# A change to a kernel

A Trainium2 kernel in Tile. Each change is traced through the code before it is run; then its result is given, and at the end why.

## The inputs

From the reference program:

~~~python
D_MODEL = 1024
BATCH = 1
SEQ = 1024
DEPTH = 1
DEC_BATCH = 1
DEC_SEQ = 32
PAST_LEN = 512
CHUNK = 64
HEAD_DIM = 64
N_HEADS_A = 8
BAND_CHUNKS_A = 8
REACH_A = BAND_CHUNKS_A * CHUNK
REL_CLIP_A = 128
N_HEADS_B = 8
N_KV_B = 2
GROUP_B = N_HEADS_B // N_KV_B
WINDOW_B = 128
BAND_CHUNKS_B = WINDOW_B // CHUNK
REACH_B = BAND_CHUNKS_B * CHUNK
N_BUCKETS = 32
T5_MAX_DIST = 128
WIDTH_A = N_HEADS_A * HEAD_DIM
WIDTH_B = N_HEADS_B * HEAD_DIM
KV_WIDTH_B = N_KV_B * HEAD_DIM
MIX_WIDTH = WIDTH_A + WIDTH_B
IN_WIDTH = 3 * WIDTH_A + WIDTH_B + 2 * KV_WIDTH_B
SPLITS = (WIDTH_A, 2 * WIDTH_A, 3 * WIDTH_A, 3 * WIDTH_A + WIDTH_B, 3 * WIDTH_A + WIDTH_B + KV_WIDTH_B)
D_FF = 2816
N_MOD = 9
FFN_RES = 0.5
EPS = 1e-6
SCALE = HEAD_DIM ** -0.5
NEG_INF = -1e30
kernel_name = "hybrid_streaming_encoder_step"
_drawn_inputs = setup_inputs
def setup_inputs(seed: int = 0) -> dict:
    key = jax.random.key(seed)
    ks = iter(jax.random.split(key, 32))
    def nrm(shape, s):
        return jax.random.normal(next(ks), shape, jnp.float32) * s
    la, lb = min(REACH_A, PAST_LEN), min(REACH_B, PAST_LEN)
    return {
        "x_prompt": nrm((BATCH, SEQ, D_MODEL), 1.0),
        "x_sample": nrm((DEC_BATCH, DEC_SEQ, D_MODEL), 1.0),
        "cache_a_k": nrm((DEPTH, DEC_BATCH, la, N_HEADS_A, HEAD_DIM), 1.0),
        "cache_a_v": nrm((DEPTH, DEC_BATCH, la, N_HEADS_A, HEAD_DIM), 1.0),
        "cache_b_k": nrm((DEPTH, DEC_BATCH, lb, N_KV_B, HEAD_DIM), 1.0),
        "cache_b_v": nrm((DEPTH, DEC_BATCH, lb, N_KV_B, HEAD_DIM), 1.0),
        "c_prompt": nrm((BATCH, D_MODEL), 1.0),
        "c_sample": nrm((DEC_BATCH, D_MODEL), 1.0),
        "w_mod": nrm((DEPTH, D_MODEL, N_MOD * D_MODEL), D_MODEL ** -0.5),
        "b_mod": nrm((DEPTH, N_MOD * D_MODEL), 0.02),
        "norm_gains": 1.0 + nrm((DEPTH, 6, D_MODEL), 0.05),
        "w1_gate": nrm((DEPTH, D_MODEL, D_FF), D_MODEL ** -0.5),
        "w1_up": nrm((DEPTH, D_MODEL, D_FF), D_MODEL ** -0.5),
        "w1_down": nrm((DEPTH, D_FF, D_MODEL), D_FF ** -0.5),
        "w_in": nrm((DEPTH, D_MODEL, IN_WIDTH), D_MODEL ** -0.5),
        "w_out": nrm((DEPTH, MIX_WIDTH, D_MODEL), MIX_WIDTH ** -0.5),
        "group_gains": 1.0 + nrm((DEPTH, MIX_WIDTH), 0.05),
        "rel_bias_a": nrm((DEPTH, N_HEADS_A, 2 * REL_CLIP_A + 1), 0.2),
        "t5_bias_table": nrm((N_HEADS_B, N_BUCKETS), 0.2),
        "sinks_b": nrm((DEPTH, N_HEADS_B), 1.0),
        "w2_gate": nrm((DEPTH, D_MODEL, D_FF), D_MODEL ** -0.5),
        "w2_up": nrm((DEPTH, D_MODEL, D_FF), D_MODEL ** -0.5),
        "w2_down": nrm((DEPTH, D_FF, D_MODEL), D_FF ** -0.5),
    }
def setup_inputs(seed=0):
    import zlib
    import numpy as np
    out = dict(_drawn_inputs(seed))
    spreads = {}
    factors = {'sinks_b': 8.0}
    for name, (base, spread) in spreads.items():
        noise = np.random.default_rng([zlib.crc32(name.encode()), seed]).standard_normal(out[name].shape)
        drawn = base * np.exp(spread * noise) if base else spread * noise
        out[name] = __import__('jax').numpy.asarray(drawn.astype(out[name].dtype))
    for name, factor in factors.items():
        out[name] = (out[name] * factor).astype(out[name].dtype)
    return out
~~~

## The kernel

This version passes the check below. Parts that the changes do not touch are left out, as marked.

~~~python
from contextlib import ExitStack
import concourse.bass as bass
import concourse.tile as tile
from concourse import mybir
from concourse._compat import with_exitstack
F32 = mybir.dt.float32
F32R = mybir.dt.float32r
I32 = mybir.dt.int32
AF = mybir.ActivationFunctionType
OP = mybir.AluOpType
AX = mybir.AxisListType
PSUM = bass.MemoryType.PSUM
DRAM = bass.MemoryType.DRAM
D = 1024
KT = D // 128
DFF = 2816
NF = DFF // 128
SEQ = 1024
# ... lines 19 to 22 left out
NEG = -1e30
TB = [(0, 384), (384, 384), (768, 288)]
SEGS = [[(0, 384, 0)], [(0, 384, 0)], [(0, 256, 0), (256, 288, 1)]]
T5_RANGES = [(-255, -91, 15), (-90, -64, 14), (-63, -46, 13), (-45, -32, 12), (-31, -23, 11),
             (-22, -16, 10), (-15, -12, 9), (-11, -8, 8), (-7, -7, 7), (-6, -6, 6), (-5, -5, 5),
# ... lines 28 to 34 stand in the diff
POOL_ADDS = (1, 2)
GN1 = 55
SC = (1, 3)
SCB = 1
JN = (1, 3)
# ... lines 40 to 45 left out
GNP = (0,)
PB = (1, 1, 1)
XFIRST = True
XAT = 99
INORDER = True
# ... lines 51 to 64 stand in the diff
KB = 0
SPLIT = "vav"
LEAD_B = 2
MANUAL = False
WAIT = 3
# ... lines 70 to 75 stand in the diff
@with_exitstack
def encoder_step(ctx: ExitStack, tc, x_prompt, x_sample, cache_a_k, cache_a_v, cache_b_k, cache_b_v,
                 c_prompt, c_sample, w_mod, b_mod, norm_gains, w1_gate, w1_up, w1_down, w_in, w_out,
                 group_gains, rel_bias_a, t5_bias_table, sinks_b, w2_gate, w2_up, w2_down,
                 y_prompt, y_sample, nak_p, nav_p, nbk_p, nbv_p, nak_s, nav_s, nbk_s, nbv_s):
    nc = tc.nc
    te, ve, ae, ge, dma = nc.tensor, nc.vector, nc.scalar, nc.gpsimd, nc.sync
    consts = ctx.enter_context(tc.tile_pool(name="consts", bufs=1))
    upool = ctx.enter_context(tc.tile_pool(name="upool", bufs=1))
    hpool = ctx.enter_context(tc.tile_pool(name="hpool", bufs=5))
    small = ctx.enter_context(tc.tile_pool(name="small", bufs=4))
    ps2 = ctx.enter_context(tc.tile_pool(name="ps2", bufs=2, space=PSUM))
# ... lines 88 to 90 left out
    phase, pools = ctx.enter_context(ExitStack()), {}
    def open_pools(name, **sizes):
        phase.close()
        pools.clear()
        for tag, bufs in sizes.items():
            pools[tag] = phase.enter_context(tc.tile_pool(name=name + tag, bufs=bufs, reuse_waits="tile"))
    def t_tile(tag, shape, name, dt=F32):
        return pools[tag].tile(shape, dt, name=name, tag=tag)
    def u_tile(tb, name, dt):
        if tb < 2:
            return upool.tile([128, KT, 384], dt, name=name, tag="u", bufs=6)
        return upool.tile([128, KT, 288], dt, name=name, tag="v", bufs=3)
    def g_tile(shape, name, dt=F32):
        return t_tile("g", shape, name, dt)
    def h_tile(shape, name, dt=F32):
        return hpool.tile(shape, dt, name=name, tag="h")
    def s_tile(shape, name, dt=F32):
        return t_tile("s", shape, name, dt)
    def p2(name, shape=(128, 2, 512)):
        return ps2.tile(list(shape), F32, name=name, tag="p2")
    def pc(name, shape=(128, 512)):
        return psc.tile(list(shape), F32, name=name, tag="pc")
    def p1(name, shape=(128, 512)):
        return ps1.tile(list(shape), F32, name=name, tag="p1")
# ... lines 115 to 117 left out
        in_order.enter_context(tc.manual_schedule(engines={mybir.EngineType.SP}))
    def load_x(tb):
        t0, w = TB[tb]
        n = w // 128
        if tb < 2:
            X = upool.tile([128, 3, D], F32, name="X", tag="u", bufs=6)
        else:
            X = upool.tile([128, 2, D], F32, name="X2", tag="v", bufs=3)
# ... lines 126 to 135 left out
    ge.iota(jp, pattern=[[1, 128]], base=0, channel_multiplier=-1)
    ident = consts.tile([128, 128], F32, name="ident")
    ve.tensor_scalar(ident, jp, 0.0, None, op0=OP.is_equal)
    ones = consts.tile([128, 1], F32, name="ones")
# ... lines 140 to 156 left out
    modT = consts.tile([128, 2, 72], F32, name="modT")
# ... lines 158 to 161 left out
    def mod_chunk(n):
        raws, k = [], 0
        for tag, nk in MODS[n]:
            r = t_tile(tag, [128, nk, 512], "wm")
# ... lines 166 to 171 left out
        pm = p1("pm")
        for kk in range(2):
# ... lines 174 to 179 left out
        pt = p1("pmt", (128, 4, 128))
# ... lines 181 to 183 left out
        ve.tensor_reduce(modT[:, :, cs], pt.rearrange("p b (g j) -> p j b g", g=4)[:, 0:2],
                         axis=AX.X, op=OP.add)
        coefs(4 * n, 4 * n + 4)
    def coefs(first, last):
        for seg in range(first // 8, (last + 7) // 8):
            lo, hi = max(first, 8 * seg), min(last, 8 * seg + 8)
            cs, ks, n = slice(lo, hi), slice(lo - 8 * seg, hi - 8 * seg), hi - lo
            ve.tensor_tensor(modT[:, :, cs], modT[:, :, cs],
                             cst[:, None, cs].to_broadcast([128, 2, n]), op=OP.add)
            sub, kind = divmod(seg, 3)
            if kind == 1:
                ve.scalar_tensor_tensor(acoef[:, sub, :, ks], modT[:, :, cs], 1.0,
                                        gain(2 * sub)[:, None, ks].to_broadcast([128, 2, n]),
                                        op0=OP.add, op1=OP.mult)
            elif kind == 2:
# ... lines 199 to 233 stand in the diff
        dma.dma_start(ta, rel_bias_a[0])
        ua = s_tile([8, 384], "ua")
        ve.memset(ua[:, 0:128], 0.0)
        ve.tensor_scalar(ua[:, 128:384], ta[:, 0:256], ta[:, 0:1], None, op0=OP.subtract)
        tt = s_tile([8, 32], "tt")
        dma.dma_start(tt, t5_bias_table)
        yield
        ubt = s_tile([8, 384], "ubt")
        for lo, hi, b in T5_RANGES:
            ve.tensor_copy(ubt[:, lo + 255:hi + 256], tt[:, b:b + 1].to_broadcast([8, hi - lo + 1]))
        ve.memset(ubt[:, 383:384], 0.0)
        rows = {}
        for kind, u in (("A", ua), ("B", ubt)):
            rows[kind] = dram.tile([8, 384], F32, name="rows_" + kind)
            dma.dma_start(rows[kind], u)
            ub[kind] = dram.tile([8, 128, 384], F32, name="skew_" + kind)
        yield
        for kind in "BA":
            for h in range(8):
                yield
                dma.dma_start(ub[kind][h], rows[kind][h:h + 1, :].to_broadcast([128, 384]))
                yield
        sk = consts.tile([128, 8], F32, name="sk")
        dma.dma_start(sk, bass.AP(tensor=sinks_b.tensor, offset=sinks_b.offset, ap=[[0, 128], [1, 8]]))
        sks = consts.tile([64, 4], F32, name="sks")
        for h in range(2):
            dma.dma_start(sks[32 * h:32 * h + 32], bass.AP(tensor=sinks_b.tensor, offset=sinks_b.offset + h,
                                                          ap=[[0, 32], [2, 4]]))
        nsk = consts.tile([128, 8], F32, name="nsk")
        ve.tensor_scalar(nsk, sk, -1.0, None, op0=OP.mult)
        ub["sk"], ub["sks"], ub["nsk"] = sk, sks, nsk
# ... lines 265 to 268 left out
        dma.dma_start(b, bass.AP(tensor=t.tensor, offset=off, ap=[[383, 128], [128 * 384, 2], [1, 256]]))
# ... lines 270 to 306 left out
        for _ in range(3):
# ... lines 308 to 313 left out
    def sumsq(src, kts, w, bank, ends, fold=True):
# ... lines 315 to 317 left out
        behind = []
        def add_up(sq, first, last):
            halves = (0,) if fold else (0, 1)
# ... lines 321 to 324 left out
        acc, first = None, True
        for c in range(n):
# ... lines 327 to 329 left out
            if fold:
# ... lines 331 to 335 left out
                acc = sq
            if behind:
                add_up(*behind.pop())
            if c in ends or not fold:
                behind.append((sq, first, c == n - 1))
                acc, first = None, False
# ... lines 342 to 357 left out
    def mean_rstd(src, kts, w, scale, ends, bank=None):
        bank = bank or pc
        pss = yield from sumsq(src, kts, w, bank, ends)
        y = rstd_cols(pss, w, scale)
        for _ in range(waits[0]):
            yield
        pr = bank("pr")
        for j, (c0, m) in enumerate(token_cols(w)):
            te.matmul(pr[:, c0:c0 + m], y[:m, j:j + 1].to_broadcast([m, 128]), ident[:m, :m], start=True, stop=True)
        yield
        return pr
    def norm_h(x, tb, j, H, ahead=0):
# ... lines 370 to 376 stand in the diff
        else:
            vs = [u_tile(tb, name, F32R) for name in ("h_hi", "h_lo")]
            hi, lo = [[v[:, k, :] for k in range(KT)] for v in vs]
            H[tb] = hi, lo, None
        def scaled(c, gated):
            n = h_tile([128, 2, 384], "n")
# ... lines 383 to 395 left out
        for c in range(KT // 2):
            n = ns[c] if ns else scaled(c, True)
            yield
            for q in range(2):
                k = 2 * c + q
                for a, b, st in SEGS[tb]:
                    sh = modT[:, st, 24 * j + k:24 * j + k + 1]
                    z = n[:, q, a:b]
                    if ns:
                        ac = acoef[:, j, st, k:k + 1]
                        ae.activation(hi[k][:, a:b], z, AF.Identity, bias=sh, scale=ac)
                        ve.tensor_scalar(z, z, ac, sh, op0=OP.mult, op1=OP.add)
# ... lines 408 to 414 stand in the diff
                            ge.tensor_tensor(lo[k][:, a:b], z, hi[k][:, a:b], op=OP.subtract)
            yield
    xs_dram = [[dram.tile([128, KT, TB[tb][1]], F32, name=f"xs{i}{tb}") for tb in range(3)] for i in range(3)]
    def resid(f, tb, j):
        w = TB[tb][1]
        r = yield from mean_rstd(f, range(KT), w, 1.0 / D, JR)
        for c in range(KT // 2):
            s = slice(2 * c, 2 * c + 2)
            x = h_tile([128, 2, 384], "xr")
            dma.dma_start(x[:, :, :w], xs_dram[j][tb][:, s, :])
# ... lines 425 to 435 left out
    def step(n):
        for _ in range(n):
            while side:
                turn[0] += 1
                i = turn[0] % min(ABREAST, len(side))
                try:
                    next(side[i])
                    break
                except StopIteration:
                    side.pop(i)
# ... lines 446 to 448 left out
    done = set()
    def begin(key, gen, first=False):
        side.insert(0 if first else len(side), marked(key, gen))
    def marked(key, gen):
        yield from gen
        done.add(key)
    def need(key):
        while key not in done:
            step(1)
    def between(f, tb, j, H):
# ... lines 459 to 468 stand in the diff
            self.r = []
            for d in range(2):
                r = t_tile("r", [128, 4, 256], "raw")
                dma.dma_start(r, wm[0, 512 * d:512 * d + 512, 256 * gi:256 * gi + 256]
                              .rearrange("(k p) n -> p k n", p=128))
                self.r.append(r)
            self.a = {f"A{f + 1}{d + 1}": self.r[d][:, :, 128 * f:128 * f + 128] for f in range(2) for d in range(2)}
            self.done, self.places = {}, []
        def of(self, name):
            a = self.a
            if name not in a:
                x, y, op = {"S1": ("A21", "A22", OP.add), "S2": ("S1", "A11", OP.subtract),
                            "S3": ("A11", "A21", OP.subtract), "S4": ("A12", "S2", OP.subtract)}[name]
                x, y = self.of(x), self.of(y)
# ... lines 483 to 510 stand in the diff
            for q, (a, b) in enumerate(((0, 0), (0, 1), (1, 0))):
                te.matmul(ps, w[a][:, k, :], x[b][k], start=first and k == 0 and q == 0,
                          stop=last and k == n - 1 and q == 2, skip_group_check=True)
    def combos(H, out, tags):
        def u(tag, name):
            if tag == "ux":
                return pools["ux"].tile([128, 2, 4, 384], F32R, name=name, tag="ux")
            return upool.tile([128, 2, 4, 384], F32R, name=name, tag="u", bufs=6)
        t = {}
        tags = dict(tags)
# ... lines 521 to 538 stand in the diff
            cut("T3", s, z11)
            ve.tensor_tensor(z10, z10, z00, op=OP.subtract)
            yield
            cut("T1", s, z10)
            ve.tensor_tensor(z00, z00, z11, op=OP.add)
            yield
            cut("T2", s, z00)
# ... lines 546 to 553 stand in the diff
            cut("T4", s, z01)
            yield
        for name in t:
            out[name] = [[t[name][:, e, k, :] for k in range(4)] for e in range(2)]
    def rounds(key):
        both, n = (0, 1, 2), NF // 2
        if key == "h3":
# ... lines 561 to 575 stand in the diff
            stages += [(r, "g"), *held, (r, "u"), (r, "d")]
        def load(i):
            if i >= len(stages) or stages[i] in loaded:
                return
# ... lines 580 to 603 stand in the diff
                if (r, f, tb) not in sl:
                    sl[r, f, tb] = s_tile([128, 384], "sl")[:, :w]
                ae.activation(sl[r, f, tb], src, AF.Silu)
                return
            v = sl[r, f, tb]
# ... lines 609 to 646 stand in the diff
                if what == "g":
                    sl[r, f, tb] = v[name]
# ... lines 649 to 668 stand in the diff
                elif name == "S3":
                    plus(v["s"], "b", "s")
                    plus(temp("c", 1, 1), "d", "s")
                    made(r, what, 1, 1, v["c"])
# ... lines 673 to 685 stand in the diff
            if mp == 0:
                owns[tb] = tb not in begun
                begun.add(tb)
                if owns[tb]:
                    F[tb] = facc(tb)
                if r == final[tb]:
                    if key_out != "y" or tb == 1:
                        finish()
                    owns[tb, "own"] = marked((key_out, tb), after(tb))
            ps = p2("dn")
            for s in range(2):
                k = 2 * mp + s
                for q in range(2):
                    g, (h, l) = gs[r, q, tb], m.w[q, k // 4]
                    te.matmul(ps[:, s, :w], h[:, k % 4, :], g[:, 0, :w], start=q == 0, stop=False)
                    te.matmul(ps[:, s, :w], h[:, k % 4, :], g[:, 1, :w], start=False, stop=False)
                    te.matmul(ps[:, s, :w], l[:, k % 4, :], g[:, 0, :w], start=False, stop=q == 1)
            o = F[tb][:, 2 * mp:2 * mp + 2, :]
            if owns[tb]:
                ae.activation(o, ps[:, :, :w], AF.Copy)
            else:
# ... lines 707 to 713 stand in the diff
        yield
        load(1)
# ... lines 716 to 766 stand in the diff
    XT, H1 = [None] * 3, [None] * 3
    def transpose_x(tb, X, xs):
        xt = XT[tb] = u_tile(tb, "xt", F32)
        for i, (t, c0, n) in enumerate(token_tiles(tb)):
            src = xs if t == SEQ else X[:, i, :]
            pt = p2("pt", (128, KT, 128))
            for k in range(KT):
                te.transpose(pt[:, k, :n], src[:n, 128 * k:128 * k + 128], ident[:n, :n])
            for hf in range(2):
                (ae.copy if hf else ve.tensor_copy)(xt[:, 4 * hf:4 * hf + 4, c0:c0 + n], pt[:, 4 * hf:4 * hf + 4, :n])
            yield
    def start(tb):
        if tb not in XIN:
            XIN[tb] = load_x(tb)
        yield from transpose_x(tb, *XIN[tb])
        yield from norm_h(XT[tb], tb, 0, H1, 0 if tb else 4)
        if tb == 2:
            for t in range(3):
# ... lines 785 to 797 stand in the diff
            next(first)
        elif o == "n":
            for said in first:
                if said == "ahead":
                    break
        elif o == "w":
            next(ffn1)
        elif o == "y":
# ... lines 806 to 809 left out
    for tb in range(3):
        begin(("h1", tb), start(tb) if tb else first)
    for _ in ffn1:
        pass
    def v_proj(ws, vt, vs):
        def piece(t, c0, n):
            tb = next(b for b in range(3) if t < sum(TB[b]) or b == 2)
            ps = p1("pv")
            hi, lo, _ = H2[tb]
            for k in range(KT):
                wt, kk = ws[k // 4], k % 4
# ... lines 821 to 829 left out
    def qk_proj(w, dst, dst_s, scale):
        def piece(tb):
            t0, wd = TB[tb]
            hi, lo, _ = H2[tb]
            ps = p1("pq")
# ... lines 835 to 845 left out
        for _ in gen:
# ... lines 847 to 870 left out
    class TileA:
        def __init__(self, p, i):
            self.p, self.i = p, i
            self.k0 = max(0, i - 4)
            self.L = (i + 1 - self.k0) * 128
            self.P, self.PT = [None, None], [None, None]
# ... lines 877 to 883 left out
        def qk(self, h):
            p, i, k0, L = self.p, self.i, self.k0, self.L
            KQ = kqa[p][0]
# ... lines 887 to 925 left out
        def __init__(self, p, i):
            self.p, self.i = p, i
            self.k0 = max(0, i - 1)
            self.nt = i + 1 - self.k0
# ... lines 930 to 985 left out
        def __init__(self, kind, p):
            self.kind, self.p = kind, p
            self.Lc = PAST if kind == "A" else WIN_B
# ... lines 989 to 1057 left out
        piece = start_qb(p, w)
        for tb in range(3):
# ... lines 1060 to 1074 left out
        piece = start_va(g, ws)
        for tb in range(3):
# ... lines 1077 to 1084 left out
    def flow_ka(p, w):
        KQ = t_tile("w", [128, 2, 1024], "KQ", F32)
        KQs = pools["m"].tile([128, 2, DEC], F32, name="KQs", bufs=3)
        kqa[p] = (KQ, KQs)
        piece = qk_proj(w, KQ[:, 0, :], KQs[:, 0, :], 1.0)
        for tb in range(3):
# ... lines 1091 to 1093 left out
        piece = qk_proj(w, KQ[:, 1, :], KQs[:, 1, :], 0.125)
        for tb in range(3):
# ... lines 1096 to 1115 left out
            prep[kind, p] = {"bias": bias, "bias_s": bias_tiles(kind, p, bias)}
# ... lines 1117 to 1121 left out
        bias = aux[:, 0].rearrange("p (h a) b -> p h (a b)", h=2)
        kc = t_tile("r", [128, 512], "kc", F32)
        prep[kind, p] = {"bias": bias, "bias_s": bias_tiles(kind, p, bias), "kc": kc, "cv": cv}
# ... lines 1125 to 1174 left out
    for tb in range(3):
# ... lines 1176 to 1197 left out
    tiles, opens = [], {}
# ... lines 1199 to 1201 left out
        tiles += [(TileB if kind == "B" else TileA)(p, i) for i in range(8)]
    for _, p, i in sorted((i + LAG * (p - 2) + (0 if i < 0 else 0), p, i) for p in (2, 3) for i in range(-1, 8)):
        if i < 0:
            opens[len(tiles)] = [("A", p)]
        tiles.append(TileA(p, i) if i >= 0 else TileS("A", p))
    whole = [max(n for n, t in enumerate(tiles) if isinstance(t, TileA) and t.i // 3 == tb) for tb in range(3)]
    ready = set()
    def flow(units):
        loaded = [primed.pop() if primed else units[0][1]()]
        for i, (key, load, run_) in enumerate(units):
# ... lines 1212 to 1250 left out
        tb, m = outs.pop(0)
# ... lines 1252 to 1259 left out
        ps = p1("wo")
# ... lines 1261 to 1280 left out
        for key in opens.get(n, []):
            while key not in ready:
                budget -= next(now, 0)
        while preps and n in opens:
# ... lines 1285 to 1294 left out
    todo = []
    for t in range(N):
        at = max(-1, t - lead(t))
# ... lines 1298 to 1307 left out
    with tc.manual_schedule(engines={mybir.EngineType.PE}) if MANUAL else ExitStack():
# ... lines 1309 to 1349 left out
    F3 = [None] * 3
    XP = {}
    def tokens_first(tb):
        xp = upool.tile([128, 3, KT, 128], F32, name="xp", tag="u", bufs=6)
        for i, (t, c0, n) in enumerate(token_tiles(tb)):
            xt = XP[tb, i] = xp[:, i]
            xr = t_tile("r", [128, KT, 128], "raw", F32)
            dma.dma_start(xr[:, :, :n], xs_dram[2][tb][:, :, c0:c0 + n])
            yield
            for hf in range(2):
                pt = p1("px", (128, 4, 128))
                for k in range(4):
                    te.transpose(pt[:n, k, :], xr[:, 4 * hf + k, :n], ident)
                ae.activation(xt[:n, 4 * hf:4 * hf + 4], pt[:n], AF.Copy)
                yield
    def finale(tb):
# ... lines 1366 to 1375 left out
        for i, (t, c0, n) in enumerate(token_tiles(tb)):
            xt = XP[tb, i]
            for k0 in (0, 4):
                pt = p1("py", (128, 4, 128))
                for k in range(4):
                    te.transpose(pt[:n, k, :], f[:, k0 + k, c0:c0 + n], ident)
                o = xt[:n, k0:k0 + 4]
                ve.scalar_tensor_tensor(o, pt[:n], y[:n, i:i + 1], o, op0=OP.mult, op1=OP.add)
                yield
# ... lines 1385 to 1400 stand in the diff
        "w_mod", "b_mod", "norm_gains", "w1_gate", "w1_up", "w1_down", "w_in", "w_out", "group_gains",
        "rel_bias_a", "t5_bias_table", "sinks_b", "w2_gate", "w2_up", "w2_down"]
_OUTS = [(1, 1024, 1024), (1, 32, 1024), (1, 1, 512, 8, 64), (1, 1, 512, 8, 64), (1, 1, 128, 2, 64),
         (1, 1, 128, 2, 64), (1, 1, 32, 8, 64), (1, 1, 32, 8, 64), (1, 1, 32, 2, 64), (1, 1, 32, 2, 64)]
def kernel(**inputs):
# ... lines 1406 to 1408 left out
    from concourse.bass_utils import run_bass_kernel_spmd as _run
    nc = _bacc.Bacc("TRN2", target_bir_lowering=False, num_devices=1, dynamic_dma_scratch_size=1024)
    arrays, args = {}, []
    for name in _INS:
        a = _np.ascontiguousarray(inputs[name])
        arrays[f"in_{name}_dram"] = a
        args.append(nc.dram_tensor(f"in_{name}_dram", a.shape, mybir.dt.from_np(a.dtype), kind="ExternalInput").ap())
    for i, shape in enumerate(_OUTS):
        args.append(nc.dram_tensor(f"out_{i}_dram", shape, F32, kind="ExternalOutput").ap())
# ... lines 1418 to 1421 left out
~~~

## The check

Each version is built for the chip and then run in the instruction-level simulator with its race detector on. The run must end, and the outputs must be finite and agree with the reference within bounds. A version can fail by a data race, a semaphore race, a deadlock, NaN or inf, wrong values, a read of memory that it has not written, or a refusal by the build. The simulator fills memory that was never written with NaN and refuses most reads of bytes that still belong to an earlier tile. Tile gives a tile its slot at its first write; tiles of one tag take their slots in the order in which the code first writes them, while other ready work may be reordered; a deadlock over slots is found when the kernel is built. The race detector takes semaphore waits and drains, with what follows from them, as order. Queue order serves between TensorE's matmuls and transposes, except in the row-tile case below; on another engine it does not order a compute instruction's write after an earlier compute instruction's read, whatever the distance. It also counts as data races, when nothing orders them, two engines on one PSUM bank and 32-partition quadrant, reads included; two matmuls from different row tiles of one tiling mode into one bank and quadrant; and two Pool instructions in which different Q7 cores both read or both write the same 16 partitions, the cores being counted from each operand's start partition. A wait on an engine's compute instruction covers its earlier compute instructions. Most reads of SBUF or PSUM bytes last written under another tensor's name are refused, padding included.

## Change 1, to the kernel above

~~~diff
--- before.py
+++ after.py
@@ -28,7 +28,7 @@
              (-4, -4, 4), (-3, -3, 3), (-2, -2, 2), (-1, -1, 1), (0, 0, 0), (1, 1, 17), (2, 2, 18),
              (3, 3, 19), (4, 4, 20), (5, 5, 21), (6, 6, 22), (7, 7, 23), (8, 11, 24), (12, 15, 25),
              (16, 22, 26), (23, 31, 27), (32, 45, 28), (46, 63, 29), (64, 90, 30), (91, 127, 31)]
-PACE = 1
+PACE = 2
 FAST = 10
 OUTSTEP = 6
 ABREAST = 1
@@ -51,14 +51,11 @@
 START = "x02nw1y3"
 LEAD = 2
 LAST = 3
-PLAIN = 7
-STEPS = {"h1": (5, 5), "h3": (6, 6)}
+PLAIN = 6
 FFN1 = {"ux": 3, "r": 4, "w": 4, "g": 6, "s": 11}
-FFN2 = {"ux": 3, "r": 4, "w": 4, "g": 6, "s": 11}
+FFN2 = {"ux": 3, "g": 6, "s": 11, "r": 4, "w": 4}
 MIX = {"w": 8, "r": 3, "g": 5, "s": 5, "m": 1}
 MODS = [(("ux", 6), ("r", 2))] * 4
-ZPOOL = (1, 0, 1, 0)
-LATE = 1
 PRIME = 0
 PFILL = 5
 KEARLY = 1
@@ -70,6 +67,7 @@
 PREP = 3
 STAGES = ((0, 34), (37, 54))
 RATE = 1.0
+INLINE = {mybir.EngineType.DVE, mybir.EngineType.Activation, mybir.EngineType.PE}
 OUTS = (0,) * 13 + (1,) * 5
 LAG = 0.5
 KEEP = [(5, 6, 7), None, None]
@@ -199,35 +197,53 @@
                 ve.scalar_tensor_tensor(gcoef[:, sub, :, ks], modT[:, :, cs], 1.0 if sub == 1 else 0.5,
                                         gain(2 * sub + 1)[:, None, ks].to_broadcast([128, 2, n]),
                                         op0=OP.mult, op1=OP.mult)
-    def mod_aside(c0, nc_):
-        w = 128 * nc_
-        acc = [s_tile([128, 384], "macc")[:, :w] for _ in range(2)]
-        for g in range(4):
-            r = h_tile([128, 2, 384], "wma")[:, :, :w]
-            dma.dma_start(r, w_mod[0, 256 * g:256 * (g + 1), 128 * c0:128 * c0 + w]
-                          .rearrange("(k p) n -> p k n", p=128))
+    def mod_all(first, last):
+        pieces = [(c0, g) for c0 in range(first, last, 3) for g in range(4)]
+        tiles = {}
+        def fetch(i):
+            if i < len(pieces):
+                c0, g = pieces[i]
+                w = 128 * min(3, last - c0)
+                r = tiles[i] = h_tile([128, 2, 384], "wma")[:, :, :w]
+                dma.dma_start(r, w_mod[0, 256 * g:256 * (g + 1), 128 * c0:128 * c0 + w]
+                              .rearrange("(k p) n -> p k n", p=128))
+        fetch(0)
+        for i, (c0, g) in enumerate(pieces):
+            n = min(3, last - c0)
+            if g == 0:
+                acc = [s_tile([128, 384], "macc")[:, :128 * n] for _ in range(2)]
+            fetch(i + 1)
+            r = tiles.pop(i)
             for kk in range(2):
                 k = 2 * g + kk
                 for j in range(2):
                     c = csil[:, k, j:j + 1]
                     if k == 0:
-                        ve.tensor_scalar(acc[j], r[:, kk], c, None, op0=OP.mult)
+                        ae.activation(acc[j], r[:, kk], AF.Copy, scale=c)
                     else:
                         ve.scalar_tensor_tensor(acc[j], r[:, kk], c, acc[j], op0=OP.mult, op1=OP.add)
                 yield
-        yield
-        yield
-        pm = pc("pms")[:, :2 * nc_].rearrange("p (j b) -> p j b", j=2)
-        for j in range(2):
-            for b in range(nc_):
-                te.matmul(pm[:, j, b:b + 1], acc[j][:, 128 * b:128 * b + 128], ones, start=j == 0 and b == 0,
-                          stop=j == 1 and b == nc_ - 1, skip_group_check=True)
-        ve.tensor_copy(modT[:, :, c0:c0 + nc_], pm)
-        coefs(c0, c0 + nc_)
-        yield
-    def mod_all(first, last):
-        for c0 in range(first, last, 3):
-            yield from mod_aside(c0, min(3, last - c0))
+            if g == 3:
+                yield
+                yield
+                pt = pc("pmt", (128, 4, 128))[:, :n]
+                for j in range(2):
+                    if j:
+                        pt = pc("pmt", (128, 4, 128))[:, :n]
+                    for b in range(n):
+                        te.transpose(pt[:, b, :], acc[j][:, 128 * b:128 * b + 128], ident)
+                    yield
+                    ve.tensor_reduce(modT[:, j, c0:c0 + n], pt, axis=AX.X, op=OP.add)
+                coefs(c0, c0 + n)
+                yield
+    def mod_and_bias():
+        bias = bias_rows()
+        for n, _ in enumerate(mod_all(16, 64)):
+            if n % 4 == 3:
+                next(bias, None)
+            yield
+        for _ in bias:
+            yield
     ub = {}
     def bias_rows():
         ta = s_tile([8, 257], "ta")
@@ -370,7 +386,7 @@
         w = TB[tb][1]
         r = yield from mean_rstd(x, range(KT), w, 1.0 / D, JN)
         if tb < 2:
-            halves = [pools["ux"].tile([128, 2, 4, 384], F32R, name="h", tag="ux") if j == 0 and tb == 0 and q == 0 else
+            halves = [pools["ux"].tile([128, 2, 4, 384], F32R, name="h", tag="ux") if (j, tb, q) == (0, 0, 0) else
                       upool.tile([128, 2, 4, 384], F32R, name="h", tag="u", bufs=6) for q in range(2)]
             hi, lo = [[halves[k // 4][:, e, k % 4, :] for k in range(KT)] for e in range(2)]
             H[tb] = hi, lo, halves
@@ -408,7 +424,7 @@
                         (ge if q else ve).tensor_tensor(lo[k][:, a:b], z, hi[k][:, a:b], op=OP.subtract)
                     else:
                         ae.activation(hi[k][:, a:b], z, AF.Identity, bias=sh)
-                        if k % 4 < 3:
+                        if k % 4 < 3 or j == 2:
                             ve.scalar_tensor_tensor(lo[k][:, a:b], z, sh, hi[k][:, a:b], op0=OP.add, op1=OP.subtract)
                         else:
                             ae.activation(z, z, AF.Identity, bias=sh)
@@ -459,10 +475,14 @@
         yield from resid(f, tb, j)
         dma.dma_start(xs_dram[j + 1][tb], f)
         yield from norm_h(f, tb, j + 1, H)
-    def pair_of(src, tag="w", at=None):
-        w = at if at is not None else t_tile(tag, [128, 2, 4, 128], "w", F32R)
+    deferred = []
+    def flush():
+        while deferred:
+            deferred.pop(0)()
+    def pair_of(src, at=None):
+        w = at if at is not None else t_tile("w", [128, 2, 4, 128], "w", F32R)
         ae.activation(w[:, 0], src, AF.Copy)
-        ve.tensor_tensor(w[:, 1], src, w[:, 0], op=OP.subtract)
+        deferred.append(lambda: ve.tensor_tensor(w[:, 1], src, w[:, 0], op=OP.subtract))
         return w[:, 0], w[:, 1]
     class Mat:
         def __init__(self, wm, gi):
@@ -483,28 +503,26 @@
                 a[name] = h_tile([128, 4, 128], "ws")
                 ve.tensor_tensor(a[name], x, y, op=op)
             return a[name]
+        def begin(self, name):
+            if name not in self.done:
+                self.done[name] = pair_of(self.of(name), self.places.pop(0) if self.places else None)
         def split(self, name):
-            if name not in self.done:
-                self.done[name] = pair_of(self.of(name), *(self.places.pop(0) if self.places else ()))
+            self.begin(name)
+            flush()
             return self.done[name]
     class Rows:
-        def __init__(self, wm, gi, tag):
-            self.raw, self.w, self.tag = [], {}, tag
+        def __init__(self, wm, gi, whole):
+            self.raw, self.w, self.whole = [], {}, {}
             for ff in (2 * gi, 2 * gi + 1):
                 r = t_tile("r", [128, KT, 128], "raw")
                 dma.dma_start(r, wm[0, 128 * ff:128 * ff + 128, :].rearrange("p (k n) -> p k n", n=128))
                 self.raw.append(r)
-        def split(self, q, hf):
-            if (q, hf) in self.w:
-                return
-            if self.tag == "w":
-                self.w[q, hf] = pair_of(self.raw[q][:, 4 * hf:4 * hf + 4])
-                return
-            t = t_tile(self.tag, [128, 2, KT, 128], "wd", F32R)
-            ae.activation(t[:, 0], self.raw[q], AF.Copy)
-            ve.tensor_tensor(t[:, 1], self.raw[q], t[:, 0], op=OP.subtract)
-            for h in range(2):
-                self.w[q, h] = t[:, 0, 4 * h:4 * h + 4], t[:, 1, 4 * h:4 * h + 4]
+            if whole:
+                self.whole = {q: t_tile("ux", [128, 2, 2, 4, 128], "wd", F32R) for q in range(2)}
+        def begin(self, q, hf):
+            if (q, hf) not in self.w:
+                at = self.whole[q][:, hf] if self.whole else None
+                self.w[q, hf] = pair_of(self.raw[q][:, 4 * hf:4 * hf + 4], at)
     def product(ps, w, x, first, last):
         n = len(x[0])
         for k in range(n):
@@ -521,18 +539,18 @@
         def cut(name, s, v):
             o = t[name]
             ae.activation(o[:, 0, s, :], v, AF.Copy)
-            ve.tensor_tensor(o[:, 1, s, :], v, o[:, 0, s, :], op=OP.subtract)
-        def whole(x, s, e):
+            deferred.append(lambda: ve.tensor_tensor(o[:, 1, s, :], v, o[:, 0, s, :], op=OP.subtract))
+        def whole(x, s):
             z = h_tile([128, 2, 384], "z")
-            e.tensor_tensor(z, x[:, 0, s, :].bitcast(F32), x[:, 1, s, :].bitcast(F32), op=OP.add)
+            ve.tensor_tensor(z, x[:, 0, s, :].bitcast(F32), x[:, 1, s, :].bitcast(F32), op=OP.add)
             return z
         for name in ("T3", "T1", "T2"):
             t[name] = u(tags[name], name.lower())
         steps = (slice(0, 2), slice(2, 4))
         for s in steps:
-            z11 = whole(H[1][2][1], s, ge)
-            z10 = whole(H[1][2][0], s, ve)
-            z00 = whole(H[0][2][0], s, ge)
+            z11 = whole(H[1][2][1], s)
+            z10 = whole(H[1][2][0], s)
+            z00 = whole(H[0][2][0], s)
             yield
             ve.tensor_tensor(z11, z11, z10, op=OP.subtract)
             yield
@@ -546,8 +564,8 @@
             yield
         t["T4"] = u(tags["T4"], "t4")
         for s in steps:
-            z01 = whole(H[0][2][1], s, ve)
-            z2 = whole(t["T2"], s, ge)
+            z01 = whole(H[0][2][1], s)
+            z2 = whole(t["T2"], s)
             yield
             ve.tensor_tensor(z01, z01, z2, op=OP.subtract)
             yield
@@ -561,15 +579,23 @@
             return [(g, (tb,)) for tb in both for g in range(LEAD)] + [(g, both) for g in range(LEAD, n)]
         return [(g, (0, 1)) for g in range(LAST)] + [(g, both) for g in range(LAST, n)] + \
             [(g, (2,)) for g in range(LAST)]
+    def paces(key, r, what, blocks, n):
+        if key == "h3":
+            return 6 if len(blocks) == 1 else 2
+        if r == 0 or len(blocks) == 1:
+            return 5
+        if r < PLAIN:
+            return (3 if len(blocks) == 2 else 2) if what == "g" else 1
+        return int(what == "g" and n not in (1, 4))
     STRASSEN = [("A11", "B11", "a", 2), ("A12", "B21", "a", 2), ("S2", "T2", "b", 0), ("S1", "T1", "d", 0),
                 ("S3", "T3", "b", 0), ("A22", "T4", "e", 2), ("A21", None, None, 2), ("S4", "B22", "d", 0)]
-    def ffn(key, H, tags, F, facc, wg, wu, wd, per_group, key_out, after, beside=lambda: None):
+    def ffn(key, H, tags, F, facc, wg, wu, wd, key_out, after, behind):
         plan = rounds(key)
         begun = set()
         final = {tb: max(i for i, (g, t) in enumerate(plan) if tb in t) for tb in range(3)}
         T, sl, gs, loaded = {}, {}, {}, {}
-        pace = 2
         fast = {r for r, (g, t) in enumerate(plan) if len(t) == 3 and (key == "h3" or g >= PLAIN)}
+        fixed = (min(fast), len(plan) - 1) if key == "h3" else (LAST, NF // 2)
         stages = []
         for r, (gi, blocks) in enumerate(plan):
             held = [stages.pop()] if r else []
@@ -580,24 +606,18 @@
             r, what = stages[i]
             gi, blocks = plan[r]
             if what == "d":
-                loaded[r, what] = Rows(wd, gi, "ux" if key == "h1" and len(blocks) == 1 else "w")
+                loaded[r, what] = Rows(wd, gi, key == "h1" and len(blocks) == 1)
             else:
                 loaded[r, what] = Mat((wg, wu)[what == "u"], gi)
-        def ready(i):
+        def ready(i, piece):
             if i >= len(stages):
                 return
             load(i)
-            r, what = stages[i]
-            m = loaded[r, what]
-            if what == "d":
-                m.split(0, 0)
-                m.split(1, 0)
-            elif r in fast:
-                m.of("S4")
-                m.split("A11")
+            m = loaded[stages[i]]
+            if stages[i][1] == "d":
+                m.begin(piece, 0)
             else:
-                m.split("A11")
-                m.split("A12")
+                m.begin(("A11", "A12")[piece])
         def made(r, what, f, tb, src):
             w = TB[tb][1]
             if what == "g":
@@ -609,38 +629,48 @@
             g = gs[r, f, tb] = g_tile([128, 2, 384], "gg", F32R)
             ve.tensor_tensor(v, v, src, op=OP.mult)
             ae.activation(g[:, 0, :w], v, AF.Copy)
-            ve.tensor_tensor(g[:, 1, :w], v, g[:, 0, :w], op=OP.subtract)
+            deferred.append(lambda: ve.tensor_tensor(g[:, 1, :w], v, g[:, 0, :w], op=OP.subtract))
         def half(tb, d):
             return [e[4 * d:4 * d + 4] for e in H[tb][:2]]
-        def plain(r, what, m, tbs, beside):
-            n = 0
-            for f in range(2):
-                w_ = [m.split(f"A{f + 1}{d + 1}") for d in range(2)]
-                for tb in tbs:
-                    w = TB[tb][1]
-                    ps = p1("gate" if what == "g" else "up")
+        def plain(r, what, m, tbs, early):
+            for d in range(2):
+                m.begin(f"A1{d + 1}")
+            todo, last = [(f, tb) for f in range(2) for tb in tbs], None
+            flush()
+            for n, (f, tb) in enumerate(todo):
+                if f and tb == tbs[0]:
                     for d in range(2):
-                        product(ps[:, :w], w_[d], half(tb, d), d == 0, d == 1)
-                        if f == 0:
-                            m.split(f"A2{d + 1}")
-                    made(r, what, f, tb, ps[:, :w])
-                    beside(n)
-                    n += 1
-                    step(STEPS[key][len(tbs) > 1 or r == 0])
-        def strassen(r, what, m, two, beside):
+                        m.begin(f"A2{d + 1}")
+                    flush()
+                w = TB[tb][1]
+                ps = p1("gate" if what == "g" else "up")
+                for d in range(2):
+                    product(ps[:, :w], m.done[f"A{f + 1}{d + 1}"], half(tb, d), d == 0, d == 1)
+                    if len(tbs) == 1 and f == 0:
+                        m.begin(f"A2{d + 1}")
+                    elif len(tbs) == 1:
+                        early(d)
+                if len(tbs) > 1:
+                    k = n - f * len(tbs)
+                    if k < 2:
+                        early(k) if f else m.begin(f"A2{k + 1}")
+                if last:
+                    made(r, what, *last)
+                flush()
+                last = f, tb, ps[:, :w]
+                step(paces(key, r, what, tbs, n))
+            made(r, what, *last)
+        def strassen(r, what, m, early):
             w, w2 = 384, TB[2][1]
             B = {"B11": half(0, 0), "B21": half(0, 1), "B22": half(1, 1), **T}
             banks, v = {}, {}
             def bank(name):
                 if name not in banks:
-                    if name in "bd":
-                        t = p2("gu")
-                        banks["b"], banks["d"] = t[:, 0, :w], t[:, 1, :w]
-                    elif name in "01":
+                    if name in "01":
                         t = p2("g2")
                         banks["0"], banks["1"] = t[:, 0, :w2], t[:, 1, :w2]
                     else:
-                        banks[name] = p1("ge")[:, :w]
+                        banks[name] = (pc if name == "e" else p1)("g" + name)[:, :w]
                 return banks[name]
             def temp(name, f, tb):
                 v[name] = s_tile([128, 384], "sl" if what == "g" else "ut")
@@ -649,20 +679,8 @@
                 return v[name]
             def plus(out, b, x):
                 ve.tensor_tensor(out, banks[b], v[x], op=OP.add)
-            seq = [x for x in STRASSEN if two or x[1]]
-            for n, (name, x, at, blk2) in enumerate(seq):
-                w_ = m.split(name)
-                for nx in seq[n + 1:n + 3]:
-                    m.split(nx[0])
-                if x:
-                    product(bank(at), w_, B[x], name in ("A11", "S2", "S1", "A22"), True)
-                if two and blk2:
-                    f, d = int(name[1]) - 1, int(name[2]) - 1
-                    product(bank(str(f)), w_, half(2, d), name in ("A11", "A22"), True)
-                beside(n)
-                if name == "A11":
-                    ae.activation(temp("s", 1, 0), banks["a"], AF.Copy)
-                elif name == "A12":
+            def after_product(name):
+                if name == "A12":
                     made(r, what, 0, 0, banks["a"])
                 elif name == "S2":
                     plus(temp("u", 0, 1), "b", "s")
@@ -673,13 +691,33 @@
                 elif name == "A22":
                     plus(v["s"], "e", "s")
                     made(r, what, 1, 0, v["s"])
+                elif name == "A21":
+                    made(r, what, 0, 2, banks["0"])
+                    made(r, what, 1, 2, banks["1"])
                 elif name == "S4":
                     plus(v["u"], "d", "u")
                     made(r, what, 0, 1, v["u"])
-                elif name == "A21":
-                    made(r, what, 0, 2, banks["0"])
-                    made(r, what, 1, 2, banks["1"])
-                step(pace)
+            names = [x[0] for x in STRASSEN]
+            for n, (name, x, at, blk2) in enumerate(STRASSEN):
+                w_ = m.done[name]
+                if x:
+                    product(bank(at), w_, B[x], name in ("A11", "S2", "S1", "A22"), True)
+                if blk2:
+                    f, d = int(name[1]) - 1, int(name[2]) - 1
+                    product(bank(str(f)), w_, half(2, d), name in ("A11", "A22"), True)
+                if n == 0:
+                    ae.activation(temp("s", 1, 0), banks["a"], AF.Copy)
+                if n < 6:
+                    m.begin(names[n + 2])
+                else:
+                    early(n - 6)
+                if n:
+                    after_product(names[n - 1])
+                flush()
+                if n < 5:
+                    m.of(names[n + 3])
+                step(paces(key, r, what, (0, 1, 2), n))
+            after_product(names[-1])
         owns = {}
         def down(r, tb, m, mp):
             w = TB[tb][1]
@@ -707,7 +745,7 @@
                 ve.tensor_tensor(o, ps[:, :, :w], o, op=OP.add)
             if r == final[tb]:
                 next(owns[tb, "own"])
-            step(1)
+            step(1 if key == "h3" or r not in fast or mp % 2 == 0 or tb == 2 else 0)
             if r == final[tb] and mp == KT // 2 - 1:
                 side.append(owns[tb, "own"])
         load(0)
@@ -716,51 +754,59 @@
         yield
         if key == "h3":
             begin((key, 2), between(F2[2], 2, 1, H3))
+        steady = ExitStack()
         for i, (r, what) in enumerate(stages):
             gi, blocks = plan[r]
-            if (key, r, what) == ("h1", 0, "u"):
+            if key == "h1" and (r, what) == (0, "u"):
                 continue
+            if what != "d":
+                for tb in blocks if r else ():
+                    need((key, tb))
+            if (r, what) == (min(fast), "g"):
+                need((key, "T"))
+            if (r, what) == (fixed[0], "g"):
+                steady.enter_context(tc.manual_schedule(engines=INLINE))
+            if (r, what) == (fixed[1], "u" if key == "h3" else "g"):
+                flush()
+                steady.close()
             load(i)
             m = loaded[r, what]
-            def nexts(n, last, i=i):
-                if n == 0:
-                    load(i + 1)
-                elif n == last:
-                    ready(i + 1)
             if what == "d":
+                load(i + 1)
+                ending = any(r == final[tb] for tb in blocks)
+                todo = [(tb, mp) for tb in blocks for mp in range(4)] if ending else \
+                    [(tb, mp) for h in range(2) for tb in blocks for mp in (2 * h, 2 * h + 1)]
                 for q in range(2):
-                    m.split(q, 0)
-                order = list(blocks)
-                ending = any(r == final[tb] for tb in order)
-                todo = [(tb, mp) for tb in order for mp in range(4)] if ending else \
-                    [(tb, mp) for h in range(2) for tb in order for mp in (2 * h, 2 * h + 1)]
+                    m.begin(q, 0)
                 for n, (tb, mp) in enumerate(todo):
-                    if n == 1:
-                        for q in range(2):
-                            m.split(q, 1)
+                    flush()
+                    if n < 2:
+                        m.begin(n, 1)
+                    if n >= len(todo) - 2:
+                        ready(i + 1, n - len(todo) + 2)
                     down(r, tb, m, mp)
-                    nexts(n, len(todo) - 3)
-            elif r == 0 and key == "h1":
+            elif key == "h1" and r == 0:
                 mu = loaded[r, "u"]
-                mu.places = [(None, p) for p in wide()] + [("r",)]
+                mu.places = wide() + [t_tile("r", [128, 2, 4, 128], "w", F32R)]
                 for tb in blocks:
                     need((key, tb))
                     last = tb == blocks[-1]
-                    plain(r, "g", m, [tb], lambda n: None)
-                    plain(r, "u", mu, [tb], lambda n, last=last: nexts(n, 1, i + 1) if last else None)
+                    plain(r, "g", m, [tb], lambda k: None)
+                    plain(r, "u", mu, [tb], lambda k, last=last: last and ready(i + 2, k))
             elif r in fast:
-                need((key, "T"))
-                strassen(r, what, m, 2 in blocks, lambda n: nexts(n, 4 if what == "g" else 5))
+                load(i + 1)
+                for name in ("A11", "A12"):
+                    m.begin(name)
+                strassen(r, what, m, lambda k: ready(i + 1, k))
             else:
-                for tb in blocks:
-                    need((key, tb))
-                if what == "g" and (key, r) in (("h1", PLAIN - 1), ("h3", 2 * LEAD)):
+                load(i + 1)
+                flush()
+                if what == "g" and r == (PLAIN - 1 if key == "h1" else 2 * LEAD):
                     begin((key, "T"), combos(H, T, tags), first=key == "h1")
-                plain(r, what, m, blocks, lambda n: nexts(n, 2 * len(blocks) - 1))
-            if what == "u" or (key, r) == ("h1", 0):
-                per_group(r)
-                if gi == NF // 2 - 1:
-                    beside()
+                plain(r, what, m, blocks, lambda k: ready(i + 1, k))
+            if what == "u" or key == "h1" and (r, what) == (0, "g"):
+                behind(r, gi)
+        flush()
     def wide():
         t = upool.tile([128, 3, 2, 4, 128], F32R, name="wu", tag="u", bufs=6)
         return [t[:, i] for i in range(3)]
@@ -785,13 +831,12 @@
                 dma.dma_start(xs_dram[0][t], XT[t])
     F1 = [None] * 3
     H2, H3 = [None] * 3, [None] * 3
-    def mod_rest(r):
+    def mod_rest(r, gi):
         if r == 0:
             in_order.close()
-            begin("mod", mod_all(16, 64))
-            begin("bias", bias_rows())
-    ffn1 = ffn("h1", H1, (("T3", "ux"), ("T1", "u"), ("T2", "ux"), ("T4", "u")), F1, lambda tb: u_tile(tb, "facc", F32), w1_gate, w1_up, w1_down, mod_rest, "h2",
-               lambda tb: between(F1[tb], tb, 0, H2))
+            begin("mod", mod_and_bias())
+    ffn1 = ffn("h1", H1, (("T3", "ux"), ("T1", "u"), ("T2", "ux"), ("T4", "u")), F1, lambda tb: u_tile(tb, "facc", F32),
+               w1_gate, w1_up, w1_down, "h2", lambda tb: between(F1[tb], tb, 0, H2), mod_rest)
     first = start(0)
     for o in START:
         if o == "x":
@@ -1385,16 +1430,17 @@
             dst = y_sample[0] if t == SEQ else y_prompt[0, t:t + 128]
             dma.dma_start(dst.rearrange("t (k c) -> t k c", c=128), xt[:n])
             yield
-    def beside():
-        for t in (1, 0, 2):
-            begin(("xp", t), tokens_first(t))
+    def behind(r, gi):
+        if r == 3 * LEAD:
+            begin("mod", mod_all(64, 72))
+        if gi == NF // 2 - 1:
+            for t in (1, 0, 2):
+                begin(("xp", t), tokens_first(t))
     open_pools("f2", **FFN2)
     def facc2(tb):
         return u_tile(tb, "facc", F32) if tb else pools["ux"].tile([128, KT, 384], F32, name="facc", tag="ux")
-    def beside_lead(r):
-        if r == 3 * LEAD:
-            begin("mod", mod_all(64, 72))
-    for _ in ffn("h3", H3, (("T3", "ux"), ("T1", "x"), ("T2", "ux"), ("T4", "x")), F3, facc2, w2_gate, w2_up, w2_down, beside_lead, "y", finale, beside):
+    for _ in ffn("h3", H3, (("T3", "ux"), ("T1", "u"), ("T2", "ux"), ("T4", "u")), F3, facc2, w2_gate, w2_up, w2_down,
+                 "y", finale, behind):
         pass
     finish()
 _INS = ["x_prompt", "x_sample", "cache_a_k", "cache_a_v", "cache_b_k", "cache_b_v", "c_prompt", "c_sample",
~~~

### Trace

1. Hunks in order.
 - Constants: PLAIN 7 to 6, STEPS, ZPOOL and LATE removed, FFN2 reordered, INLINE added (DVE, Activation, PE).
 - mod_all: prefetches "wma" h tiles, first product on ScalarE, sums through PE transposes into pc banks. mod_and_bias interleaves bias_rows.
 - norm_h: the tile choice is reworded, and the j == 2 branch is wider.
 - pair_of, cut and made push the low-half subtract into `deferred`; flush() issues it.
 - Mat.begin, Rows.begin: split becomes begin plus flush; the "ux" weight tiles are made in Rows.
 - combos: all `whole` sums on VectorE.
 - paces, plain, strassen: new step counts; banks a, b, d in p1, e in pc; products read one step late.
 - ffn loop: `steady` holds `tc.manual_schedule(engines=INLINE)`; combos starts at r = PLAIN - 1.
 - Callers: mod_rest, behind, tags "x" become "u".

2. mod_all operands. `ae.activation(acc[j], r[:, kk], AF.Copy, scale=c)` takes a [128,1] scale in SBUF; the Trainium skill's ScalarE page lists scale as an immediate or a per-partition pointer. The transposes put column 128b+j on partition j, and the reduce over X sums the 128 partial rows into `modT[:, j, c0:c0 + n]`, shape [128, n]. The values agree with the removed matmul by ones.

3. Are deferred low halves issued before their readers? In plain, `flush()` stands after A11 and A12 are begun and again after A21 and A22. In strassen at n=0, A11 was flushed either by the last iteration of "d" or by n=6 of the preceding strassen; A12 is flushed at the end of n=0, before n=1. In "d", n=0 flushes (q,0), and (q,1), begun at n=0 and 1, is flushed by n=2, where mp=2 first reads it when there is one block or an ending. The last `made` of "u" is flushed at the next stage's first flush, before its "d". `whole(t["T2"], s)` for the second slice reads T2's low half four combos steps after its cut. With h1's pace of 2 a flush lies between; h3's 6+6 steps put the cut at step 10, and the flush in "d" precedes step 13. These close.

4. strassen's banks. A11 and A12 go to a; `after_product("A12")` reads a at n=2, before d is first written at n=3. S2's b is read at n=3, before S3 accumulates into b at n=4. S3's sums read b and d at n=5, before S4 accumulates into d at n=7. e is written at n=5 and read at n=6. Two p1 slots suffice: a is finished when d starts. The pc slot count is in the lines left out. The order of the algebra is kept.

5. "w" slots: in strassen w_n, w_{n+1} and w_{n+2} are live, three of four. In "d" four are live, and `ready` on the last two trips takes those of half 0, last read earlier. "r": two per stage, current and next. "g": six per full round, and the earlier round's are read in (r-1,"d") before (r,"u"). "s": 6 sl, 3 ut and 2 macc make at most 11 of 11 in a fast "u" stage. That is tight but sufficient.

6. Manual order raises a new question: can a first write wait for a slot whose release comes later on the same engine? For h1, `fixed = (LAST, NF // 2)` is (3, 11), so `steady.enter_context` happens at (3,"g") and closes at (11,"g"). Between them DVE, Activation and PE keep code order. combos starts inside this span: `r == (PLAIN - 1 if key == "h1" ...)` is r=5, at "g", with `first=True`. ABREAST is 1, so `step` always takes side[0], which is combos.

7. Steps of combos by hand. Each slice has five yields: (1) whole ×3, (2) z11, (3) T3, (4) T1, (5) T2; steps 6 to 10 repeat this. Then T4: (11) whole ×2, (12) subtract, (13) `cut("T4", s, z01)`. In (5,"g") paces gives 2, because r=5 < PLAIN and there are three blocks; six iterations give 12 steps. The next stage is (4,"d"); its first `down` ends with `step(1 ...)`, since round 4 is not in fast. That is step 13: T4's first write, a ScalarE copy.

8. Does tag "u" (bufs=6) have a slot for T4 there? Holders:
 - H1[0] half 1, one (half 0 is in "ux", by `(j, tb, q) == (0, 0, 0)`).
 - H1[1], two halves.
 - F1 for tb 0 and 1: `F[tb] = facc(tb)` from (0,"d"), two, accumulated until round 10.
 - T1, from `("T1", "u")`, one.

 That makes six. T4, also "u", is the seventh. The "ux" slots hold H1[0] half 0, T3 and T2, so they do not help.

9. Which of the six can be freed? T1, B21 and B22 (H1[0] half 1, H1[1] half 1) are operands of the fast rounds, and the faccs stay live. Only H1[1] half 0 dies early, as STRASSEN uses no B12. Yet round 5 is plain: (5,"u") comes after (4,"d") and runs `product(..., half(tb, d), ...)` with tb=1, d=0, which reads H1[1] half 0. So T4's slot is released only after those matmuls.

10. Can those matmuls come first? ScalarE is in INLINE, so everything traced after the T4 copy on ScalarE follows it. At n=1 of (4,"d"), `m.begin(n, 1)` issues the `ae.activation` for the (1,1) down weights, already behind the blocked copy. The (5,"u") weights A11 and A12 come from `ready(i + 1, ...)` on the last two trips of (4,"d"), also `ae.activation`, also behind it. PE cannot run (5,"u") without them. The cycle is: T4 copy waits for the release of H1[1] half 0; that waits for the (5,"u") matmuls; those wait for weight copies queued behind the T4 copy.

11. Could steps be fewer, so that T4 falls later? Postponing it past the tb=1 reads of (5,"u") would need another generator to take steps, but `side.insert(0, ...)` with ABREAST 1 excludes that. The 12 downs of (4,"d") give 12 more steps, so T4 falls well before (5,"u"). Before the change nothing in h1 bound ScalarE to code order in these rounds, so a blocked T4 copy could stand aside while the weights were made.

12. A second, weaker place: T2's deferred subtract (step 5) is unflushed at step 6, which takes three h tiles. If mod_all then holds two "wma" tiles, the new z00 waits for a subtract later on DVE. That depends on a count in lines left out. In h3 the manual span starts at (6,"g"), after `need((key, "T"))`, so T4 there is clear of it.

13. Weighing: the T4 slot cycle follows from printed counts and does not depend on timing, provided manual_schedule keeps code order on ScalarE. The h-tile case is only possible. Nothing found gives wrong values or unwritten reads. The expected first failure is a slot deadlock, reported when the kernel is built.

Verdict before the run: it deadlocks (chance of passing: 13 in 100).

### Result

The version deadlocked.

~~~text
DeadlockException: Deadlock detected!
Tile t4_3238 (needed by I-3266, InstActivation from kernel.py::541) is waiting for a slot of tag 'u' of pool 'upool' (bufs=6); all of that tag's slots are held by facc_1057, facc_1099, h_252, h_481, h_482, t1_3062.
Tile raw_3467 (needed by I-3468, InstDMACopy from kernel.py::492) is waiting for a slot of tag 'r' of pool 'f1r' (bufs=4); all of that tag's slots are held by raw_3030, raw_3246, raw_3248, raw_3465.
Tile dn_3305 (needed by I-3306, InstMatmult from kernel.py::738) is waiting for a slot of tag 'p2' of pool 'ps2' (bufs=2); all of that tag's slots are held by dn_3271, dn_3290.
If the tiles on a line above must be live at the same time, raise bufs= for their tag or give some of them another tag.
  line 1464, in kernel: with _tile.TileContext(nc, schedule_with_timeline_sim=True) as tc:
~~~

## Trying a fix

Steps 7 to 10 found it: t4_3238 is their seventh "u" tile; the six holders are facc_1057, facc_1099, h_252, h_481, h_482 and t1_3062. The "raw" and "dn" lines follow from the blocked copy. In h1, code order must begin after round 5.

~~~diff
--- before.py
+++ after.py
@@ -596,5 +596,5 @@
         T, sl, gs, loaded = {}, {}, {}, {}
         fast = {r for r, (g, t) in enumerate(plan) if len(t) == 3 and (key == "h3" or g >= PLAIN)}
-        fixed = (min(fast), len(plan) - 1) if key == "h3" else (LAST, NF // 2)
+        fixed = (min(fast), len(plan) - 1) if key == "h3" else (min(fast), NF // 2)
         stages = []
         for r, (gi, blocks) in enumerate(plan):
~~~

The span now opens at (6,"g"), after the need for "T". ScalarE can leave the T4 copy aside and make the (5,"u") weights, whose matmuls release H1[1] half 0. The h-tile case of step 12 also falls outside code order. Until T4 lands its two z01 tiles and two "wma" tiles hold four of five h slots. The fast rounds in code order were never reached and may hide a second slot fault in "s", "h" or the pc banks. Chance of passing: 70 in 100.

The patched version deadlocked.

~~~text
DeadlockException: Deadlock detected!
Tile raw_16888 (needed by I-16889, InstDMACopy from kernel.py::492) is waiting for a slot of tag 'r' of pool 'f2r' (bufs=4); all of that tag's slots are held by raw_16427, raw_16429, raw_16671, raw_16673.
Tile wma_16865 (needed by I-16866, InstDMACopy from kernel.py::208) is waiting for a slot of tag 'h' of pool 'hpool' (bufs=5); all of that tag's slots are held by wma_16554, wma_16640, wma_16665, wma_16710, wma_16745.
Tile pmt_16609 (needed by I-16610, InstMatmult from kernel.py::234) is waiting for a slot of tag 'pc' of pool 'psc' (bufs=1); all of that tag's slots are held by ge_16577.
If the tiles on a line above must be live at the same time, raise bufs= for their tag or give some of them another tag.
  line 1464, in kernel: with _tile.TileContext(nc, schedule_with_timeline_sim=True) as tc:
~~~

### A second try, on top of the first

The first fault is gone: no line names t4 or "u", and pool f2r shows h3 running. Another fault, hidden until now, shows. "pc" has one slot, held by ge_16577, strassen's bank e; pmt_16609 waits for it. e is written at n=5 and read by the VectorE add traced at n=6. mod_all(64, 72) starts after (6,"u"). In (7,"g"), pace 2 spends ten turns by n=4, so n=5 takes turn 11, the pmt transposes, and turn 12, their tensor_reduce. In INLINE order that reduce precedes the add freeing e: a cycle. The "wma" and likely "raw" lines follow. The change set off both pace and order. A repair must allow only one turn between e's write and read, as h1's paces already do, keeping all banks.

~~~diff
--- before.py
+++ after.py
@@ -582,5 +582,5 @@
     def paces(key, r, what, blocks, n):
         if key == "h3":
-            return 6 if len(blocks) == 1 else 2
+            return 6 if len(blocks) == 1 else 2 - (n == 5)
         if r == 0 or len(blocks) == 1:
             return 5
~~~

One turn can end with pmt transposes but cannot also reduce them, so VectorE reaches the add on e first. In (7,"u") turn 37 writes pmt at n=4; e waits for the reduce of turn 38, which needs nothing later, and the second pmt waits for the add at n=6. Two "ws" and two "wma" tiles fit five h slots, and "s" needs at most 11. The finale and the "xp" tiles, not reached before, remain the main risk, with races. Chance of passing: 70 in 100.

The patched version passed the check.

The patch cures both slot faults for the build and check; it was not run on a chip. In h1, code order is given up from (3,"g") to (6,"g"); in h3, one turn is given up at n=5 of every fast stage. "code order must begin after round 5" is false: a T4 written after (5,"u") would also do. "A repair must allow only one turn" is also false: e could take another tag. "The change set off both pace and order" is false of the pace: the removed `pace = 2` already gave two turns per product in h3. Sharing one "pc" slot still depends on paces.

## Why change 1 failed

The rule comes from the code and the messages: when a first write waits for a slot, no work that the release needs may stand, on an engine held to code order, behind that write or behind work that waits for it. In h1, before the change, no such span covered combos, so weight copies could pass a waiting T4.

The second fault needs only VectorE in code order. TensorE's transposes wait for the bank e to be released, VectorE's reduce waits for those transposes, and the add that would release e stands behind the reduce. A generator turn placed between the bank's write and its read may therefore take that bank's tag, but may not also make VectorE wait for the result.

Before the change, e stood in p1, and `mod_aside` issued its matmuls and the `tensor_copy` that emptied their bank in one turn. The change moved e to pc, the tag of the `mod_all` transposes, and held VectorE to code order over h3's fast rounds. The `yield` it put between transposes and reduce is not a cause: without it, a single turn between e's write and its read could close the same cycle.

On a chip. The build stops while the instructions are being ordered, so no program exists and nothing reaches a chip.

The trace in hindsight. Steps 6 to 10 decided the first fault and hold.

Step 3 is false at one place: "A11 was flushed either by the last iteration of "d" or by n=6 of the preceding strassen". Before (6,"g") a plain stage runs, and its flushes issue it. A12 waits for the end of n=0 only after a "d"; a plain stage or n=7 of a strassen has already flushed it.

Step 12 leaves its case open. The slot count is printed, `hpool` with bufs=5 against six tiles wanted there if two "wma" are live; whether two are live depends on how many turns `mod_all` has had, which rests in part on yields in lines left out. The first build got past that place; the patched version has it outside code order.

Step 4 left the pc slot count open, and the second message gives it as 1. Its check of e looked only at strassen's own reads, not at the `mod_all` turns between them, so the trace missed the second fault. Step 13 assumed that manual_schedule keeps ScalarE in code order, and the first message bears it out.

To carry over. When a change puts engines under a manual schedule, take each first write that needs a full tag's slot and find the readers and writers of the tile to be released. Check that none of these, nor anything they need, stands, on one of those engines, behind that write or behind work that waits for it. Work traced later on another engine is safe if neither it nor anything ahead of it there waits for the write or needs work that stands behind it. Include the writes of generators stepped in between.
